# A change to a kernel

A Trainium2 kernel in Tile for eight cores. Each change is traced through the code before it is run; then its result is given, and at the end why.

## The inputs

From the reference program:

~~~python
D_MODEL = 1024
BATCH = 1
SEQ = 512
DEPTH = 1
PLE_DIM = 256
GRID_W = 64
ATTN_HEAD_DIM = 64
ATTN_HEADS = (D_MODEL // 2) // ATTN_HEAD_DIM
ATTN_KV_HEADS = ATTN_HEADS // 4
RET_HEAD_DIM = 128
RET_HEADS = (D_MODEL // 2) // RET_HEAD_DIM
ATTN_Q_W = ATTN_HEADS * ATTN_HEAD_DIM
ATTN_KV_W = ATTN_KV_HEADS * ATTN_HEAD_DIM
RET_W = RET_HEADS * RET_HEAD_DIM
IN_SPLITS = (ATTN_Q_W, ATTN_KV_W, ATTN_KV_W, RET_W, RET_W, RET_W, RET_W, D_MODEL, D_MODEL)
IN_W = ATTN_Q_W + 2 * ATTN_KV_W + 4 * RET_W + 2 * D_MODEL
D_FF = 4 * D_MODEL
Q_BLOCK = 128
RET_CHUNK = 128
ROPE_THETA = 10000.0
NORM_EPS = 1e-6
GN_EPS = 1e-5
kernel_name = "hybrid_gqa_retention_gated_encoder"
_drawn_inputs = setup_float32
def setup_float32(seed: int = 0) -> dict:
    key = jax.random.key(0)
    ks = jax.random.split(key, 20)
    f32 = jnp.float32
    def w(k, shape, fan_in):
        return jax.random.normal(k, shape, f32) * (fan_in ** -0.5)
    def gain(k, shape):
        return 1.0 + 0.05 * jax.random.normal(k, shape, f32)
    gamma0 = 1.0 - 2.0 ** (-5.0 - jnp.arange(RET_HEADS, dtype=f32))
    logit0 = jnp.log(gamma0) - jnp.log1p(-gamma0)
    decay_logit = logit0[None, None, :] + 0.05 * jax.random.normal(ks[5], (DEPTH, 2, RET_HEADS), f32)
    return {
        "x": jax.random.normal(ks[0], (BATCH, SEQ, D_MODEL), f32),
        "p": jax.random.normal(ks[1], (DEPTH, BATCH, SEQ, PLE_DIM), f32),
        "mix_norm": gain(ks[2], (DEPTH, D_MODEL)),
        "w_in": w(ks[3], (DEPTH, D_MODEL, IN_W), D_MODEL),
        "attn_q_norm": gain(ks[4], (DEPTH, ATTN_HEAD_DIM)),
        "attn_k_norm": gain(ks[6], (DEPTH, ATTN_HEAD_DIM)),
        "ret_decay_logit": decay_logit,
        "ret_norm_gain": gain(ks[7], (DEPTH, RET_W)),
        "w_attn_o": w(ks[8], (DEPTH, ATTN_Q_W, D_MODEL), ATTN_Q_W),
        "w_ret_o": w(ks[9], (DEPTH, RET_W, D_MODEL), RET_W),
        "w_out": w(ks[10], (DEPTH, D_MODEL, D_MODEL), D_MODEL),
        "mlp_norm": gain(ks[11], (DEPTH, D_MODEL)),
        "w_up": w(ks[12], (DEPTH, D_MODEL, D_FF), D_MODEL),
        "w_down": w(ks[13], (DEPTH, D_FF, D_MODEL), D_FF),
        "ple_norm": gain(ks[14], (DEPTH, D_MODEL)),
        "w_ple_gate": w(ks[15], (DEPTH, D_MODEL, D_MODEL), D_MODEL),
        "w_ple": w(ks[16], (DEPTH, PLE_DIM, D_MODEL), PLE_DIM),
        "final_norm": gain(ks[17], (D_MODEL,)),
    }
def setup_float32(seed=0):
    import zlib
    import numpy as np
    out = dict(_drawn_inputs(seed))
    spreads = {}
    factors = {'attn_q_norm': 8.0, 'attn_k_norm': 8.0, 'ret_norm_gain': 3.557, 'ple_norm': 27.29}
    for name, (base, spread) in spreads.items():
        noise = np.random.default_rng([zlib.crc32(name.encode()), seed]).standard_normal(out[name].shape)
        drawn = base * np.exp(spread * noise) if base else spread * noise
        out[name] = __import__('jax').numpy.asarray(drawn.astype(out[name].dtype))
    for name, factor in factors.items():
        out[name] = (out[name] * factor).astype(out[name].dtype)
    return out
def setup_inputs():
    return {k: jnp.asarray(v).astype(jnp.bfloat16) for k, v in setup_float32(0).items()}
~~~

## The kernel

This version passes the check below. Parts that the changes do not touch are left out, as marked.

~~~python
import ml_dtypes
import numpy as np
import concourse.bass as bass
from concourse import mybir
from concourse.kernels.custom_comms.operand import DstId, remote_transfer
from concourse.libnrt import PhysicalAddress, get_dma_mask_from_physical, logical_to_physical_core_id
G8 = [list(range(8))]
BF = mybir.dt.bfloat16
F32 = mybir.dt.float32
AF = mybir.ActivationFunctionType
ALU = mybir.AluOpType
AX = mybir.AxisListType
CORES = ("core_a", "core_b", "hbm")
def input_shard_spec():
    return {
        "p": (None, None, CORES, None),
        "w_up": (None, None, CORES),
        "w_down": (None, CORES, None),
    }
def _rope(head_dim):
    n = head_dim // 4
    freqs = (10000.0 ** (-np.arange(n, dtype=np.float32) / n)).astype(np.float32)
    row = np.repeat(np.arange(8, dtype=np.float32), 64)
    col = np.tile(np.arange(64, dtype=np.float32), 8)
    ang = np.concatenate([row[:, None] * freqs, col[:, None] * freqs], -1)
    return np.cos(ang).astype(np.float32), np.sin(ang).astype(np.float32)
def _tables():
    ca, sa = _rope(64)
    cr, sr = _rope(128)
    ta = np.stack([ca, sa], 1).reshape(4, 128, 2, 32).transpose(1, 0, 2, 3)
    tr = np.stack([cr, sr], 1)
    tk = np.zeros((2, 128, 4, 2, 64), np.float32)
    tk[0] = (tr * 128 ** -0.25).reshape(4, 128, 2, 64).transpose(1, 0, 2, 3)
    tk[1, :, :, 0] = 1.0
    off = np.zeros((2, 128, 1), np.float32)
    off[1] = 256.0
    bf = ml_dtypes.bfloat16
    return np.ascontiguousarray(ta.reshape(128, 256)), tk.reshape(256, 512).astype(bf), off.reshape(256, 1)
def kernel(tc, ins, outs):
    nc = tc.nc
    out = outs[0]
    ta_d, tk_d, off_d = [nc.inline_tensor(t, name=n) for t, n in zip(_tables(), ("tab_a", "tab_k", "tab_off"))]
    w_in = ins["w_in"]
    with tc.sbuf_pool(name="sb", bufs=1) as sb, tc.psum_pool(name="psp", bufs=8) as pp, \
            tc.manual_schedule(engines={mybir.EngineType.PE, mybir.EngineType.Activation, mybir.EngineType.DVE, mybir.EngineType.SP, mybir.EngineType.Pool}):
        SHARE = {"rl": "xn", "distl": "xn", "dn": "hT", "mA": "qa", "mB": "qb",
                 "sm": "CT", "x1p": "ST", "yf": "junk1", "sq3": "junk0", "esb": "dw", "gt": "dist", "outn": "thg", "gp": "gsl"}
        def T(shape, dt, name):
            return sb.tile(shape, dt, name=name, tag=SHARE.get(name, name))
        def PS(shape, dt, name):
            return pp.tile(shape, dt, name=name, tag="ps")
# ... lines 52 to 56 left out
        ZP = [(0, 1), (1, 1), (2, 2), (4, 2), (6, 2)]
        z_rx = [T([128, 8, n, 64], BF, f"z_rx{i}") for i, (_, n) in enumerate(ZP)]
        ZK = [(i, j) for i, (_, n) in enumerate(ZP) for j in range(n)]
        PIECES = [(0, 2), (2, 2), (4, 2), (6, 1), (7, 1)]
        m_rx = [T([128, 8, n, 64], BF, f"m_rx{i}") for i, (_, n) in enumerate(PIECES)]
        out_rx = T([128, 8, 512], BF, "out_rx")[:]
        shared = [t[:] for t in (kv_rx, qg_rx, *g_rxs, oT_rx, ry_rx, *z_rx, *m_rx)] + [out_rx]
        ones = T([128, 128], BF, "ones")
        nc.vector.memset(ones[:], 1.0)
        wz = T([128, 512], BF, "wz")
        nc.vector.memset(wz[:], 0.0)
# ... lines 68 to 70 left out
        nc.vector.memset(out_rx, 0.0)
        ident = T([128, 128], BF, "ident")
        nc.gpsimd.affine_select(out=ident[:], in_=ones[:], compare_op=ALU.is_equal, fill=0.0, base=0,
                                pattern=[[-1, 128]], channel_multiplier=1)
        xn = T([128, 4, 1024], BF, "xn")
        gn8 = T([8, 128], BF, "gn8")
        gn16 = T([16, 128], BF, "gn16")
        nc.sync.dma_start(out=gn8[0:8, :], in_=ins["mix_norm"][0, :].rearrange("(k p) -> k p", p=128))
        for t in range(4):
            (nc.sync if t == 1 else nc.scalar).dma_start(out=xn[:, t, :], in_=ins["x"][0, t * 128:(t + 1) * 128, :])
        nc.scalar.preload_act_table_set("natural_log_exp_and_others")
        ta = T([128, 4, 2, 32], F32, "ta")
# ... lines 83 to 88 left out
        nc.sync.dma_start(out=off[:], in_=off_d[bass.ds(hf * 128, 128), :])
        def wload(dst, col, n):
            nc.sync.dma_start(out=dst, in_=w_in[0, :, bass.ds(col, n)].rearrange("(k p) n -> p k n", p=128))
        wA = T([128, 8, 192], BF, "wA")
        wload(wA[:, :, 0:64], pid * 64, 64)
        wload(wA[:, :, 64:128], kvh * 64 + 512, 64)
        wload(wA[:, :, 128:192], kvh * 64 + 640, 64)
        nc.sync.dma_start(out=ta[:], in_=ta_d[:, :].rearrange("p (a b c) -> p a b c", a=4, b=2))
        nc.sync.dma_start(out=aqk[:, 0, :], in_=ins["attn_q_norm"][0, :].partition_broadcast(128))
        nc.sync.dma_start(out=aqk[:, 1, :], in_=ins["attn_k_norm"][0, :].partition_broadcast(128))
        dl = T([128, 2], BF, "dl")
        nc.sync.dma_start(out=dl[:], in_=ins["ret_decay_logit"][0, :, bass.ds(h, 1)].rearrange("a b -> (a b)").partition_broadcast(128))
        wR = T([128, 8, 128], BF, "wR")
        wload(wR[:], h * 128 + hf * 512 + 1280, 128)
# ... lines 103 to 105 left out
        wload(wQ[:], h * 128 + hf * 1536 + 768, 128)
        wG = T([128, 8, 256], BF, "wG")
        wload(wG[:], pid * 256 + 2816, 256)
        rgn = T([128, 128], BF, "rgn")
        nc.sync.dma_start(out=rgn[:], in_=ins["ret_norm_gain"][0, bass.ds(h * 128, 128)].partition_broadcast(128))
        xo = T([64, 1024], BF, "xo")
        nc.sync.dma_start(out=xo[:], in_=ins["x"][0, bass.ds(pid * 64, 64), :])
        wao = T([128, 4, 1024], BF, "wao")
        for j in range(4):
            nc.sync.dma_start(out=wao[:, j, :], in_=ins["w_attn_o"][0, :, :].rearrange("(r j p) n -> j r p n", r=8, j=4)[j])
        wro = T([128, 4, 1024], BF, "wro")
        wout = T([128, 8, 1024], BF, "wout")
        wup = T([128, 8, 512], BF, "wup")
        wdn = T([128, 4, 1024], BF, "wdn")
        wpg = T([128, 8, 1024], BF, "wpg")
        wpl = T([128, 2, 1024], BF, "wpl")
        pn = T([64, 256], BF, "pn")
        fgb = T([2, 512], BF, "fgb")
        def kload(dst, src, i, n, gate=None):
            if gate is not None:
                nc.vector.tensor_copy(out=dst[0:1, i, 0:1], in_=gate)
            nc.sync.dma_start(out=dst[:, i:i + n, :], in_=src[0, i * 128:(i + n) * 128, :].rearrange("(k p) n -> p k n", p=128))
        def load_wout(i, gate=None):
            g, hh = i // 2, i % 2
            dst = wout[:].rearrange("p (b k g) n -> p b g k n", b=2, g=2)[:, hh, g]
            if gate is not None:
                nc.vector.tensor_copy(out=dst[0:1, 0, 0:1], in_=gate)
            nc.sync.dma_start(out=dst, in_=ins["w_out"][0].rearrange("(b k g p) n -> b g p k n", b=2, g=2, p=128)[hh, g])
        nc.gpsimd.dma_start(out=fgb[:], in_=ins["final_norm"][:].rearrange("(c d) -> c d", c=2))
        for i, n in enumerate(("mlp_norm", "ple_norm")):
            nc.gpsimd.dma_start(out=gn16[i * 8:8 + i * 8, :], in_=ins[n][0, :].rearrange("(k p) -> k p", p=128))
        mhalf = T([128, 64], F32, "mhalf")
        nc.gpsimd.memset(mhalf[:], -0.5)
        def rsqrt_pool(dst, src, n, p=128):
            nc.gpsimd.tensor_tensor(out=dst, in0=src, in1=mhalf[0:p, 0:n], op=ALU.pow)
        def rsqrt_act(dst, src, scale):
            nc.scalar.activation(out=dst, in_=src, func=AF.Ln, scale=scale, bias=eps[:, 0:1])
            nc.scalar.activation(out=dst, in_=dst, func=AF.Exp, scale=-0.5)
        dist = T([128, 640], F32, "dist")
        nc.gpsimd.iota(dist[:], pattern=[[1, 640]], base=-384, channel_multiplier=-1, allow_small_or_imprecise_dtypes=True)
        vv = T([128, 4, 65], BF, "vv")
        nc.gpsimd.memset(vv[:, :, 64:65], 1.0)
        qkT = T([65, 2, 512], BF, "qkT")
        nc.gpsimd.memset(qkT[64:65, 1, :], 1.0)
        def warm(n):
            pw = PS([128, 512], F32, "warm_ps")
            for i in range(n):
                nc.tensor.matmul(pw[:], ones[:], wz[:], start=True, stop=True)
        warm(7)
        with tc.collective(replica_groups=G8, shared_outs=shared, sems=6 + 5 + len(PIECES) + 4) as cc:
            sems = list(cc.sems)
            def send(dst, src, **kw):
                s = sems.pop(0)
                inc = cc.remote_dma_broadcast_einops(dst, src, remote_sem=s, **kw)
                cc.wait_inc(s, inc, acquire=[dst])
            def p2p(acquire, inc, targets):
                sem = sems.pop(0)
                for arm in tc.SwitchCoreId([mybir.EngineType.Pool], n=512):
                    rank = arm.logical % 8
                    transfers = []
                    todo = targets(rank)
                    for i, (r, dst, src) in enumerate(todo):
                        to = logical_to_physical_core_id(arm.logical - rank + r, arm.node_id_4, trn_type="TRN2")
                        pa = PhysicalAddress.from_phys(to)
# ... lines 170 to 172 left out
                        mask = sum(1 << e for e in free[i * w:i * w + w])
                        transfers.append(remote_transfer(dst_ids=[DstId(rid=pa.rid, pnc=pa.pnc)], dma_engine_mask=mask, remote_sem=sem.sem, src=src, dst=dst))
                    cc.remote_dma_fused(transfers)
                cc.wait_inc(sem, inc, acquire=[acquire])
            QUARTER = [(slice(c * 64, c * 64 + 64), slice(e * 256, e * 256 + 256)) for e in range(2) for c in range(2)]
            def gather0(dst, src):
                four = [sems.pop(0) for _ in range(4)]
                for arm in tc.SwitchCoreId([mybir.EngineType.Pool], n=512):
# ... lines 181 to 185 left out
                    for i, sem in enumerate(four):
                        c2, ch = QUARTER[i]
                        cc.remote_dma(dst[c2, rank, ch], src[c2, ch], remote_sem=sem, pid=pa.pnc, routing_id=pa.rid, dma_engine_mask=mask)
                    if rank == 0:
                        for i, sem in enumerate(four):
                            c2, ch = QUARTER[i]
                            cc.wait_inc(sem, 64, acquire=[dst[c2, :, ch]])
            gf = T([128, 24], F32, "gf")
            gps = PS([128, 8], BF, "gps")
            nc.tensor.transpose(gps[:], gn8[0:8, :], ident[0:8, 0:8])
            nc.vector.tensor_copy(out=gf[:, 0:8], in_=gps[:])
            ss1 = T([128, 4], F32, "ss1")
# ... lines 198 to 200 left out
            def sq_act(t):
                nc.scalar.activation(out=junk[0][:], in_=xn[:, t, :], func=AF.Square, accum_out=ss1[:, t:t + 1])
            def sq_dve(t):
                nc.vector.scalar_tensor_tensor(out=junk[1][:], in0=xn[:, t, :], scalar=1.0, in1=xn[:, t, :], op0=ALU.mult,
                                               op1=ALU.mult, accum_out=ss1[:, t:t + 1])
            def rst(t):
                if t == 2:
                    nc.scalar.activation(out=rstd1[:, t:t + 1], in_=ss1[:, t:t + 1], func=AF.Ln, bias=eps[:, 1:2])
                    nc.scalar.activation(out=rstd1[:, t:t + 1], in_=rstd1[:, t:t + 1], func=AF.Exp, scale=-0.5)
                else:
                    nc.gpsimd.tensor_scalar(out=rstd1[:, t:t + 1], in0=ss1[:, t:t + 1], scalar1=1024e-6, scalar2=None, op0=ALU.add)
                    rsqrt_pool(rstd1[:, t:t + 1], rstd1[:, t:t + 1], 1)
            dgx = T([128, 4, 128], BF, "dgx")
            def scl(t):
                (nc.gpsimd if t < 2 else nc.vector).tensor_scalar(out=dgx[:, t], in0=ident[:], scalar1=rstd1[:, t:t + 1], scalar2=32.0, op0=ALU.mult, op1=ALU.mult)
            psX = {}
            def xT(t):
                for b in range(2):
                    ps = psX[t, b] = PS([128, 4, 128], F32, "xT_ps")
                    for k in range(4):
                        kt = b * 4 + k
                        nc.tensor.matmul(ps[:, k], xn[:, t, kt * 128:(kt + 1) * 128], dgx[:, t], start=True, stop=True)
            def xD(t):
                nc.vector.tensor_tensor(out=hT[:, 0:4, t * 128:(t + 1) * 128], in0=psX[t, 0][:], in1=gf[:, 0:4].unsqueeze(2).broadcast_to([128, 4, 128]), op=ALU.mult)
            def xA(t):
                for kt in range(4, 8):
                    nc.scalar.activation(out=hT[:, kt, t * 128:(t + 1) * 128], in_=psX[t, 1][:, kt - 4], func=AF.Copy, scale=gf[:, kt:kt + 1])
# ... lines 228 to 250 left out
            CT = T([128, 4, 2, 64], F32, "CT")
            ST = T([128, 4, 2, 64], F32, "ST")
            def tabA():
                b4 = lambda ap: ap.unsqueeze(1).broadcast_to([128, 4, 2, 32])
                g1, g2 = b4(aqk[:, :, 0:32]), b4(aqk[:, :, 32:64])
                tt = lambda i: ta[:, :, i, :].unsqueeze(2).broadcast_to([128, 4, 2, 32])
                nc.gpsimd.tensor_tensor(out=CT[:, :, :, 0:32], in0=tt(0), in1=g1, op=ALU.mult)
                nc.gpsimd.tensor_tensor(out=CT[:, :, :, 32:64], in0=tt(0), in1=g2, op=ALU.mult)
                nc.gpsimd.tensor_tensor(out=ST[:, :, :, 32:64], in0=tt(1), in1=g1, op=ALU.mult)
            def tabB():
                for i in range(2):
                    nc.vector.scalar_tensor_tensor(out=ST[:, :, i, 0:32], in0=ta[:, :, 1, :], scalar=-1.0, in1=aqk[:, i, 32:64].unsqueeze(1).broadcast_to([128, 4, 32]),
                                                   op0=ALU.mult, op1=ALU.mult)
# ... lines 264 to 271 left out
            def projA(t):
                if t % 2 == 0:
                    psA[t // 2] = PS([128, 2, 192], F32, "A_ps")
                for kt in range(8):
                    nc.tensor.matmul(psA[t // 2][:, t % 2], hT[:, kt, t * 128:(t + 1) * 128], wA[:, kt, :], start=(kt == 0), stop=(kt == 7))
            def qkA(hh):
                return psA[hh][:, :, 0:128].rearrange("p t (a d) -> p t a d", a=2)
            def statA(hh):
                nc.scalar.activation(out=sqj[:, hh * 2:hh * 2 + 2], in_=qkA(hh), func=AF.Square)
            def sumA(hh):
                s2 = slice(hh * 2, hh * 2 + 2)
                nc.vector.tensor_reduce(out=ssq[:, s2], in_=sqj[:, s2], axis=AX.X, op=ALU.add)
            def normA(hh):
                s2 = slice(hh * 2, hh * 2 + 2)
                rsqrt_act(rqk[:, s2], ssq[:, s2], 1.0 / 64)
                nc.vector.tensor_tensor(out=qn[:, s2], in0=qkA(hh), in1=rqk[:, s2].unsqueeze(3).broadcast_to([128, 2, 2, 64]), op=ALU.mult)
            def evacV(hh):
                nc.scalar.copy(out=vv[:, hh * 2:hh * 2 + 2, 0:64], in_=psA[hh][:, :, 128:192])
            def ropeA(hh):
                s2 = slice(hh * 2, hh * 2 + 2)
                nc.vector.tensor_tensor(out=qa[:, s2], in0=qn[:, s2], in1=CT[:, s2], op=ALU.mult)
                nc.vector.tensor_tensor(out=qb[:, s2, :, 0:32], in0=qn[:, s2, :, 32:64], in1=ST[:, s2, :, 0:32], op=ALU.mult)
                nc.vector.tensor_tensor(out=qb[:, s2, :, 32:64], in0=qn[:, s2, :, 0:32], in1=ST[:, s2, :, 32:64], op=ALU.mult)
                nc.vector.tensor_tensor(out=qr[:, s2], in0=qa[:, s2], in1=qb[:, s2], op=ALU.add)
            def transA(hh):
                pt = PS([64, 2, 256], BF, "qkT_ps")
                for t2 in range(2):
                    t = hh * 2 + t2
                    for a in range(2):
                        nc.tensor.transpose(pt[:, a, t2 * 128:(t2 + 1) * 128], qr[:, t, a, :], ident[:])
                nc.vector.tensor_copy(out=qkT[0:64, :, hh * 256:(hh + 1) * 256], in_=pt[:])
            rkf = T([128, 2, 4, 128], BF, "rkf")
            ka = T([128, 2, 128], BF, "ka")
            kb = T([128, 2, 128], BF, "kb")
            kx = T([128, 2, 4, 128], BF, "kx")
            def rope128(dst, a, b, src, tab, n, eng):
                half = lambda ap, i: ap[:, :, i * 64:(i + 1) * 64]
                c2 = tab[:, :, 0, :].unsqueeze(2).broadcast_to([128, n, 2, 64])
                eng.tensor_tensor(out=a.rearrange("p t (a d) -> p t a d", a=2), in0=src.rearrange("p t (a d) -> p t a d", a=2), in1=c2, op=ALU.mult)
                eng.tensor_tensor(out=half(b, 0), in0=half(src, 1), in1=tab[:, :, 1, :], op=ALU.mult)
                eng.tensor_tensor(out=half(b, 1), in0=half(src, 0), in1=tab[:, :, 1, :], op=ALU.mult)
                eng.tensor_tensor(out=half(dst, 0), in0=half(a, 0), in1=half(b, 0), op=ALU.subtract)
                eng.tensor_tensor(out=half(dst, 1), in0=half(a, 1), in1=half(b, 1), op=ALU.add)
            psK = {}
            def projK(a, t):
                if t % 2 == 0:
                    psK[a, t // 2] = PS([128, 2, 128], F32, "K_ps")
                w = (wR, wQ)[a]
                for kt in range(8):
                    nc.tensor.matmul(psK[a, t // 2][:, t % 2], hT[:, kt, t * 128:(t + 1) * 128], w[:, kt, :], start=(kt == 0), stop=(kt == 7))
            def evacK(a, hh):
                s2 = slice(hh * 2, hh * 2 + 2)
                nc.scalar.copy(out=rkf[:, a, s2], in_=psK[a, hh][:])
            kap = T([128, 2, 128], BF, "kap")
            kbp = T([128, 2, 128], BF, "kbp")
            def ropeK(a, hh, pool=False):
                s2 = slice(hh * 2, hh * 2 + 2)
                if pool:
                    rope128(kx[:, a, s2], kap[:], kbp[:], rkf[:, a, s2], tkb[:, s2], 2, nc.gpsimd)
                else:
                    rope128(kx[:, a, s2], ka[:], kb[:], rkf[:, a, s2], tkb[:, s2], 2, nc.vector)
            def shareK():
                p2p(kv_rx[:], 16, lambda rank: [(r, kv_rx[:, rank % 2], kx[:, 0]) for r in (rank, rank ^ 1)])
            def shareQ():
                p2p(qg_rx[:], 16, lambda rank: [(r, qg_rx[:, rank % 2], kx[:, 1, r % 2 * 2:r % 2 * 2 + 2]) for r in (rank, rank ^ 1)])
            kT = T([128, 512], BF, "kT")
            def transK():
                pk = [PS([128, 256], BF, "rkT_ps") for _ in range(2)]
                for jt in range(4):
                    nc.tensor.transpose(pk[jt // 2][:, jt % 2 * 128:(jt % 2 + 1) * 128], kv_rx[:, 0, jt], ident[:])
                nc.vector.tensor_copy(out=kT[:, 0:256], in_=pk[0][:])
                nc.scalar.copy(out=kT[:, 256:512], in_=pk[1][:])
            negm = T([128, 4], BF, "negm")
            PT = T([128, 4, 512], BF, "PT")
            psS = {}
            def scoreS(t):
                psS[t] = PS([128, 512], F32, "S_ps")
                nc.tensor.matmul(psS[t][:], qkT[0:64, 0, t * 128:(t + 1) * 128], qkT[0:64, 1, :], start=True, stop=True)
            def maxS(t):
                nc.vector.tensor_reduce(out=negm[:, t:t + 1], in_=psS[t][:], axis=AX.X, op=ALU.max, negate=True)
            def rowmax(hh):
                psm = PS([1, 256], F32, "m_ps")
                for t2 in range(2):
                    t = hh * 2 + t2
                    nc.tensor.matmul(psm[:, t2 * 128:(t2 + 1) * 128], negm[:, t:t + 1], ident[:], start=True, stop=True)
                nc.scalar.copy(out=qkT[64:65, 0, hh * 256:hh * 256 + 256], in_=psm[:])
            def scoreT(hh):
                cols = slice(hh * 256, hh * 256 + 256)
                for k2 in range(2):
                    ps = PS([128, 2, 256], F32, "ST_ps")
                    for k1 in range(2):
                        kt = k2 * 2 + k1
                        nc.tensor.matmul(ps[:, k1, :], qkT[:, 1, kt * 128:(kt + 1) * 128], qkT[:, 0, cols], start=True, stop=True)
                    nc.scalar.activation(out=PT[:, k2 * 2:k2 * 2 + 2, cols], in_=ps[:], func=AF.Exp, scale=0.125)
            rec = T([128, 4], F32, "rec")
            on = T([128, 4, 64], BF, "on")
            def pv(hh):
                pso = PS([128, 2, 65], F32, "o_ps")
                for t2 in range(2):
                    t = hh * 2 + t2
                    for kt in range(4):
                        nc.tensor.matmul(pso[:, t2, :], PT[:, kt, t * 128:(t + 1) * 128], vv[:, kt, :], start=(kt == 0), stop=(kt == 3))
                s2 = slice(hh * 2, hh * 2 + 2)
                nc.vector.reciprocal(out=rec[:, s2], in_=pso[:, :, 64])
                for t2 in range(2):
                    t = hh * 2 + t2
                    nc.scalar.activation(out=on[:, t, :], in_=pso[:, t2, 0:64], func=AF.Copy, scale=rec[:, t:t + 1])
            oT = T([64, 512], BF, "oT")
            def transO():
                pst = PS([64, 512], BF, "oT_ps")
                for t in range(4):
                    nc.tensor.transpose(pst[:, t * 128:(t + 1) * 128], on[:, t, :], ident[:])
                nc.scalar.copy(out=oT[:], in_=pst[:])
                send(oT_rx[:], oT[:], rearrange="R (j p) (S f) -> S (R p) j f", sizes={"j": 4, "p": 16})
            da = T([128, 2], F32, "da")
# ... lines 387 to 391 left out
            def decay_m():
                nc.gpsimd.tensor_scalar(out=cst[:, 0:1], in0=off[:], scalar1=-1.0, scalar2=None, op0=ALU.mult)
                nc.gpsimd.tensor_scalar(out=dm[:], in0=dist[:], scalar1=cst[:, 0:1], scalar2=None, op0=ALU.min)
            def decay1():
                nc.gpsimd.tensor_tensor(out=dw[:], in0=dm[:], in1=cst[:, 1:2].broadcast_to([128, 640]), op=ALU.mult)
            def decay_a():
                nc.scalar.activation(out=da[:], in_=dl[:], func=AF.Abs)
                nc.scalar.activation(out=da[:], in_=da[:], func=AF.Exp, scale=-1.0)
                nc.scalar.activation(out=da[:], in_=da[:], func=AF.Ln, bias=1.0)
            def decay():
                nc.vector.scalar_tensor_tensor(out=lg[:], in0=dl[:], scalar=0.0, in1=da[:], op0=ALU.min, op1=ALU.subtract)
                nc.vector.scalar_tensor_tensor(out=cst[:, 1:2], in0=lg[:, 0:1], scalar=-1.0, in1=lg[:, 1:2], op0=ALU.mult, op1=ALU.subtract)
                nc.vector.tensor_tensor(out=cst[:, 2:3], in0=cst[:, 0:1], in1=lg[:, 1:2], op=ALU.mult)
            rgnh = T([128, 128], F32, "rgnh")
            distl = T([128, 640], F32, "distl")
            def distlf():
                nc.scalar.activation(out=distl[:], in_=dist[:], func=AF.Copy, scale=lg[:, 0:1])
            def decay2():
                nc.gpsimd.tensor_tensor(out=dw[:], in0=distl[:], in1=dw[:], op=ALU.add)
            def decay_exp():
                nc.scalar.activation(out=Dm[:], in_=dw[:], func=AF.Exp, bias=cst[:, 2:3])
            rqT = T([128, 256], BF, "rqT")
            def transQ():
                pq = PS([128, 256], BF, "rqT_ps")
                for it in range(2):
                    nc.tensor.transpose(pq[:, it * 128:(it + 1) * 128], qg_rx[:, 0, it], ident[:])
                nc.vector.tensor_copy(out=rqT[:], in_=pq[:])
            RS = T([128, 4, 256], BF, "RS")
            def scoreR(j2):
                ps = PS([128, 2, 256], F32, "R_ps")
                for j in range(2):
                    jt = j2 * 2 + j
                    nc.tensor.matmul(ps[:, j, :], kT[:, jt * 128:(jt + 1) * 128], rqT[:], start=True, stop=True)
                for j in range(2):
                    jt = j2 * 2 + j
                    nc.vector.tensor_tensor(out=RS[:, jt, :], in0=ps[:, j, :], in1=Dm[:, 384 - jt * 128:640 - jt * 128], op=ALU.mult)
            bst = T([128, 2, 6], F32, "bst")
            mv = T([128, 2, 2], F32, "mv")
            vr = T([128, 2], F32, "vr")
            grs = T([128, 2], F32, "grs")
            thg = T([128, 2, 128], F32, "thg")
            gsl = T([128, 2, 128], F32, "gsl")
            ryn = T([128, 2, 128], BF, "ryn")
            ryT = T([128, 256], BF, "ryT")
            rgh = T([128, 2, 128], F32, "rgh")
            def silu_a():
                nc.gpsimd.tensor_tensor(out=rgh[:], in0=qg_rx[:, 1], in1=rgnh[:].unsqueeze(1).broadcast_to([128, 2, 128]), op=ALU.mult)
            def silu_b():
                nc.scalar.activation(out=thg[:], in_=qg_rx[:, 1], func=AF.Tanh, scale=0.5)
            def silu_c():
                nc.gpsimd.tensor_tensor(out=gsl[:], in0=thg[:], in1=rgh[:], op=ALU.mult)
                nc.gpsimd.tensor_tensor(out=gsl[:], in0=gsl[:], in1=rgh[:], op=ALU.add)
            psY = []
            def retY():
                psy = PS([128, 2, 128], F32, "y_ps")
                psY.append(psy)
                for it in range(2):
                    for jt in range(4):
                        nc.tensor.matmul(psy[:, it, :], RS[:, jt, it * 128:(it + 1) * 128], kv_rx[:, 1, jt], start=(jt == 0), stop=(jt == 3))
            def retS():
                psy = psY[0]
                for it in range(2):
                    nc.vector.bn_stats(out=bst[:, it, :], in_=psy[:, it, :])
                for it in range(2):
                    nc.vector.bn_aggr(out=mv[:, it, :], in_=bst[:, it, :])
                nc.vector.tensor_scalar(out=vr[:], in0=mv[:, :, 1], scalar1=1e-5, scalar2=None, op0=ALU.add)
                rsqrt_pool(grs[:], vr[:], 2)
            dgy = T([128, 2, 128], BF, "dgy")
            def retN():
                psy = psY[0]
                for it in range(2):
                    nc.vector.scalar_tensor_tensor(out=ryn[:, it, :], in0=psy[:, it, :], scalar=mv[:, it, 0:1], in1=gsl[:, it, :],
                                                   op0=ALU.subtract, op1=ALU.mult)
            def retD():
                for it in range(2):
                    nc.vector.tensor_scalar(out=dgy[:, it, :], in0=ident[:], scalar1=grs[:, it:it + 1], scalar2=None, op0=ALU.mult)
            def transY():
                psyt = PS([128, 256], F32, "yT_ps")
                for it in range(2):
                    nc.tensor.matmul(psyt[:, it * 128:(it + 1) * 128], ryn[:, it, :], dgy[:, it, :], start=True, stop=True)
                nc.vector.tensor_copy(out=ryT[:], in_=psyt[:])
                p2p(ry_rx[:], 12, lambda rank: [(rank % 2 * 4 + s, ry_rx[:, rank // 2], ryT[:, s * 64:s * 64 + 64]) for s in range(4)])
            tg = T([128, 2, 512], BF, "tg")
            ev = lambda ap, g: ap.rearrange("p (a b) f -> p a b f", b=2)[:, :, g, :]
            psG = [None, None]
            def sendG(g):
                send(g_rxs[g][:], tg[:, g, :], rearrange="R p (S f) -> S p R f")
            def projG(g, k0, k1):
                if k0 == 0:
                    psG[g] = PS([128, 512], F32, "G_ps")
                ps = psG[g]
                for kt in range(k0, k1):
                    nc.tensor.matmul(ps[:], wG[:, kt, g * 128:(g + 1) * 128], hT[:, kt, :], start=(kt == 0), stop=(kt == 7))
            def gateT(g):
                nc.scalar.activation(out=tg[:, g, :], in_=psG[g][:], func=AF.Tanh, scale=0.5)
                sendG(g)
            def gps2():
                gp = PS([128, 16], BF, "gps2")
                nc.tensor.transpose(gp[:], gn16[:], ident[0:16, 0:16])
                nc.vector.tensor_copy(out=gf[:, 8:24], in_=gp[:])
            tabA()
# ... lines 493 to 496 left out
            xD(3)
            projA(1)
            decay_a()
            tabB()
            decay()
            decay1()
            projA(2)
            statA(0)
            sumA(0)
            projA(3)
            statA(1)
            normA(0)
            sumA(1)
            ropeA(0)
            for t in range(4):
                projK(0, t)
            evacK(0, 0)
            normA(1)
            evacK(0, 1)
            nc.scalar.preload_act_table_set("exp_and_others")
            ropeK(0, 0, pool=True)
            ropeK(0, 1, pool=True)
            projK(1, 0)
            projK(1, 1)
            ropeA(1)
            gps2()
            transA(0)
            projK(1, 2)
            projK(1, 3)
            shareK()
            kload(wro, ins["w_ret_o"], 0, 1, kx[0:1, 0, 3, 0:1])
            evacK(1, 0)
            evacK(1, 1)
            evacV(0)
            evacV(1)
            distlf()
            transA(1)
            ropeK(1, 0)
            ropeK(1, 1)
            shareQ()
            decay2()
            kload(wro, ins["w_ret_o"], 1, 1, kx[0:1, 1, 3, 0:1])
            kload(wro, ins["w_ret_o"], 2, 2)
            for i in range(2):
                load_wout(i)
            nc.gpsimd.tensor_scalar(out=rgnh[:], in0=rgn[:], scalar1=0.5, scalar2=None, op0=ALU.mult)
            projG(0, 0, 4)
            scoreS(0)
            scoreS(1)
            scoreS(2)
            scoreS(3)
            maxS(0)
            maxS(1)
            projG(0, 4, 8)
            transK()
            maxS(2)
            rowmax(0)
            scoreT(0)
            maxS(3)
            decay_exp()
            transQ()
            silu_a()
            scoreR(0)
            scoreR(1)
            rowmax(1)
            scoreT(1)
            silu_b()
            silu_c()
            projG(1, 0, 4)
            retY()
            retS()
            gateT(0)
            pv(0)
            pv(1)
            projG(1, 4, 8)
            retN()
            retD()
            transY()
            gateT(1)
            transO()
            ident2 = T([128, 128], BF, "ident2")
            nc.gpsimd.tensor_scalar(out=ident2[:], in0=ident[:], scalar1=2.0, scalar2=None, op0=ALU.mult)
            half = T([2, 128], BF, "half")
            nc.gpsimd.affine_select(out=half[:], in_=ones[0:2, :], compare_op=ALU.is_ge, fill=0.0, base=0, pattern=[[1, 128]], channel_multiplier=-64)
            nc.gpsimd.affine_select(out=half[:], in_=half[:], compare_op=ALU.is_ge, fill=0.0, base=63, pattern=[[-1, 128]], channel_multiplier=64)
            pair = T([128, 128], F32, "pair")
            for a in range(2):
                nc.gpsimd.tensor_copy(out=pair[:, a * 64:a * 64 + 64], in_=ident[:, 0:64])
                nc.gpsimd.tensor_tensor(out=pair[:, a * 64:a * 64 + 64], in0=pair[:, a * 64:a * 64 + 64], in1=ident[:, 64:128], op=ALU.add)
            load_wout(2, ryT[0:1, 0:1])
            load_wout(3)
            kload(wup, ins["w_up"], 0, 4)
            pxo = PS([128, 8, 64], BF, "xoT_ps")
            for kt in range(8):
                nc.tensor.transpose(pxo[:, kt, :], xo[:, kt * 128:(kt + 1) * 128], ident[0:64, 0:64])
            warm(3)
            xoT = T([128, 8, 64], BF, "xoT")
            nc.scalar.copy(out=xoT[:], in_=pxo[:])
            mg = T([128, 8, 64], BF, "mg")
            mA = T([128, 8, 64], BF, "mA")
            mB = T([128, 2, 4, 64], BF, "mB")
            pr = [PS([128, 4, 64], F32, f"Br_ps{i}") for i in range(2)]
            pa = [PS([128, 4, 64], F32, f"Ba_ps{i}") for i in range(2)]
            kload(wpl, ins["w_ple"], 0, 1)
            nc.sync.dma_start(out=pn[:], in_=ins["p"][0, 0, :, :])
            warm(1)
            for g in range(2):
                for m4 in range(4):
                    m = m4 * 2 + g
                    for kt in range(4):
                        nc.tensor.matmul(pr[g][:, m4, :], wro[:, kt, m * 128:(m + 1) * 128],
                                         ry_rx[:, kt, :], start=(kt == 0), stop=(kt == 3))
                for m4 in range(4):
                    m = m4 * 2 + g
                    for kt in range(4):
                        nc.tensor.matmul(pa[g][:, m4, :], wao[:, kt, m * 128:(m + 1) * 128], oT_rx[:, kt, :], start=(kt == 0), stop=(kt == 3))
                nc.vector.scalar_tensor_tensor(out=mB[:, g], in0=g_rxs[g][:, 4:8], scalar=1.0, in1=pr[g][:], op0=ALU.add, op1=ALU.mult)
                nc.vector.scalar_tensor_tensor(out=ev(mA[:], g), in0=g_rxs[g][:, 0:4], scalar=1.0, in1=pa[g][:], op0=ALU.add, op1=ALU.mult)
                nc.vector.tensor_tensor(out=ev(mg[:], g), in0=ev(mA[:], g), in1=mB[:, g], op=ALU.add)
            gh = T([128, 8], F32, "gh")
            nc.vector.tensor_scalar(out=gh[:], in0=gf[:, 8:16], scalar1=0.5, scalar2=None, op0=ALU.mult)
            pc = [PS([128, 2, 64], F32, f"C_ps{i}") for i in range(4)]
            z = T([128, 8, 64], BF, "z")
            x1 = T([128, 8, 64], F32, "x1")
            sq1 = T([128, 8, 64], BF, "sq1")
            for m in range(8):
                nc.tensor.matmul(pc[m // 2][:, m % 2, :], ident2[:], xoT[:, m, :], start=(m % 2 == 0), stop=False)
            for k4 in range(2):
                for m in range(8):
                    for kt in range(k4, 8, 2):
                        nc.tensor.matmul(pc[m // 2][:, m % 2, :], wout[:, kt, m * 128:(m + 1) * 128], mg[:, kt, :], start=False, stop=(kt == 7 and m % 2 == 1))
                    if k4 == 1 and m % 2 == 1:
                        i = m // 2
                        nc.vector.tensor_tensor(out=z[:, m - 1:m + 1, :], in0=pc[i][:], in1=gh[:, m - 1:m + 1].unsqueeze(2).broadcast_to([128, 2, 64]), op=ALU.mult)
                        for j, (m0, n) in enumerate(ZP):
                            if m0 in (m - 1, m):
                                send(z_rx[j][:], z[:, m0:m0 + n], repeat="R p k f -> S p R k f")
            for i in range(4):
                sl = slice(i * 2, i * 2 + 2)
                nc.scalar.activation(out=sq1[:, sl], in_=pc[i][:], func=AF.Square, scale=0.5)
                nc.scalar.mul(out=x1[:, sl], in_=pc[i][:], mul=0.5)
            kload(wup, ins["w_up"], 4, 4, z[0:1, 7, 0:1])
            for i in range(2):
                kload(wdn, ins["w_down"], i * 2, 2)
            for i in range(4):
                kload(wpg, ins["w_ple_gate"], i * 2, 2, z[0:1, 7, 0:1])
            kload(wpl, ins["w_ple"], 1, 1, z[0:1, 7, 0:1])
            r1sq = T([128, 64], F32, "r1sq")
            def stat1():
                ps1 = PS([128, 64], F32, "ss1_ps")
                for kt in range(8):
                    nc.tensor.matmul(ps1[:], ones[:], sq1[:, kt, :], start=(kt == 0), stop=(kt == 7))
                nc.vector.tensor_scalar(out=r1sq[:], in0=ps1[:], scalar1=1.0 / 1024, scalar2=1e-6, op0=ALU.mult, op1=ALU.add)
                nc.vector.reciprocal(out=r1sq[:], in_=r1sq[:])
            pu = [PS([128, 512], F32, f"u_ps{d}") for d in range(4)]
            uT = T([128, 4, 512], BF, "uT")
            rl = T([128, 4, 512], F32, "rl")
            def up(k2, d):
                for kt in k2:
                    i, j = ZK[kt]
                    nc.tensor.matmul(pu[d][:].rearrange("p (r f) -> p r f", r=8), wup[:, kt, d * 128:(d + 1) * 128], z_rx[i][:, :, j, :],
                                     start=(kt == 0), stop=(kt == 7))
            def relu2(d):
                nc.scalar.activation(out=rl[:, d, :], in_=pu[d][:], func=AF.Relu)
                nc.vector.tensor_tensor(out=uT[:, d, :], in0=rl[:, d, :], in1=rl[:, d, :], op=ALU.mult)
# ... lines 662 to 672 left out
            def scaleG(kt):
                nc.vector.tensor_scalar(out=wpg[:, kt, :], in0=wpg[:, kt, :], scalar1=gf[:, 16 + kt:17 + kt], scalar2=None, op0=ALU.mult)
            z2 = T([128, 8, 64], BF, "z2")
            sq2 = T([128, 8, 64], BF, "sq2")
            sm = T([128, 8, 64], F32, "sm")
            x1p = T([128, 8, 64], F32, "x1p")
            dn = T([128, 8, 512], BF, "dn")
            psD = [None] * 8
            def down(m, ds):
                if psD[m] is None:
                    psD[m] = PS([128, 512], F32, "d_ps")
                ps = psD[m]
                for d in ds:
                    nc.tensor.matmul(ps[:], wdn[:, d, m * 128:(m + 1) * 128], uT[:, d, :], start=(d == 0), stop=(d == 3))
                if ds[-1] == 3:
                    nc.scalar.copy(out=dn[:, m, :], in_=ps[:])
            def sendD(i):
                m0, n = PIECES[i]
                send(m_rx[i][:], dn[:, m0:m0 + n, :], rearrange="R p m (S f) -> S p R m f")
            pe_ = PS([128, 8, 64], F32, "E_ps")
            ps2 = PS([64, 1], F32, "ss2_ps")
            def reduce(i):
# ... lines 695 to 697 left out
                if i < 3:
                    nc.vector.tensor_reduce(out=sm[:, sl], in_=m_rx[i][:].rearrange("p r m f -> p m f r"), axis=AX.X, op=ALU.add)
                    nc.vector.tensor_tensor(out=sm[:, sl], in0=sm[:, sl], in1=r1b, op=ALU.mult)
                else:
                    ps = PS([128, n, 64], F32, "rs_ps")
                    for r in range(8):
                        nc.tensor.matmul(ps[:], ident[:], m_rx[i][:, r], start=(r == 0), stop=(r == 7))
                    nc.vector.tensor_tensor(out=sm[:, sl], in0=ps[:], in1=r1b, op=ALU.mult)
                nc.vector.tensor_tensor(out=z2[:, sl], in0=sm[:, sl], in1=x1[:, sl], op=ALU.add)
            def reduceA(i):
                m0, n = PIECES[i]
                sl = slice(m0, m0 + n)
                nc.scalar.activation(out=sq2[:, sl], in_=z2[:, sl], func=AF.Square)
            def gateE(i):
                m0, n = PIECES[i]
                for kt in range(m0, m0 + n):
                    for m in range(8):
                        nc.tensor.matmul(pe_[:, m, :], wpg[:, kt, m * 128:(m + 1) * 128], z2[:, kt, :], start=(kt == 0 and m == 0), stop=(kt == 7 and m == 7))
            def sumE(i):
                m0, n = PIECES[i]
                for kt in range(m0, m0 + n):
                    nc.tensor.matmul(ps2[:], sq2[:, kt, :], ones[:, 0:1], start=(kt == 0), stop=(kt == 7))
            pleh = T([128, 8, 64], BF, "pleh")
            fg32 = T([128, 512], BF, "fg32")
            def fgain():
                psf = PS([128, 512], F32, "fg_ps")
                nc.tensor.matmul(psf[:], half[:], fgb[:], start=True, stop=True)
                nc.scalar.mul(out=fg32[:], in_=psf[:], mul=32.0)
            def ple():
                ppt = PS([128, 2, 64], BF, "pT_ps")
                for kt in range(2):
                    nc.tensor.transpose(ppt[:, kt, :], pn[:, kt * 128:(kt + 1) * 128], ident[0:64, 0:64])
                pT = T([128, 2, 64], BF, "pT")
                nc.scalar.copy(out=pT[:], in_=ppt[:])
                return pT
            def ple2(pT):
                ppl = PS([128, 8, 64], F32, "ple_ps")
                for m in range(8):
                    for kt in range(2):
                        nc.tensor.matmul(ppl[:, m, :], wpl[:, kt, m * 128:(m + 1) * 128], pT[:, kt, :], start=(kt == 0), stop=(kt == 1))
                nc.scalar.mul(out=pleh[:], in_=ppl[:], mul=0.5)
            def addP():
                nc.gpsimd.tensor_tensor(out=x1p[:], in0=x1[:], in1=pleh[:], op=ALU.add)
            ALL = (0, 1, 2, 3)
# ... lines 742 to 836 left out
~~~

## The check

Each version is built for the chip and then run in the instruction-level simulator with its race detector on. The run must end, and the outputs must be finite and agree with the reference within bounds. A version can fail by a data race, a semaphore race, a deadlock, NaN or inf, wrong values, a read of memory that it has not written, or a refusal by the build. The simulator fills memory that was never written with NaN and refuses most reads of bytes that still belong to an earlier tile. Tile gives a tile its slot at its first write; tiles of one tag take their slots in the order in which the code first writes them, while other ready work may be reordered; a deadlock over slots is found when the kernel is built.

## Change 1, to the kernel above

~~~diff
--- before.py
+++ after.py
@@ -121,9 +121,9 @@
         wpl = T([128, 2, 1024], BF, "wpl")
         pn = T([64, 256], BF, "pn")
         fgb = T([2, 512], BF, "fgb")
-        def kload(dst, src, i, n, gate=None):
+        def kload(dst, src, i, n, gate=None, eng=nc.vector):
             if gate is not None:
-                nc.vector.tensor_copy(out=dst[0:1, i, 0:1], in_=gate)
+                eng.tensor_copy(out=dst[0:1, i, 0:1], in_=gate)
             nc.sync.dma_start(out=dst[:, i:i + n, :], in_=src[0, i * 128:(i + n) * 128, :].rearrange("(k p) n -> p k n", p=128))
         def load_wout(i, gate=None):
             g, hh = i // 2, i % 2
@@ -147,6 +147,8 @@
         nc.gpsimd.memset(vv[:, :, 64:65], 1.0)
         qkT = T([65, 2, 512], BF, "qkT")
         nc.gpsimd.memset(qkT[64:65, 1, :], 1.0)
+        ident2 = T([128, 128], BF, "ident2")
+        nc.gpsimd.tensor_scalar(out=ident2[:], in0=ident[:], scalar1=2.0, scalar2=None, op0=ALU.mult)
         def warm(n):
             pw = PS([128, 512], F32, "warm_ps")
             for i in range(n):
@@ -299,7 +301,10 @@
                     t = hh * 2 + t2
                     for a in range(2):
                         nc.tensor.transpose(pt[:, a, t2 * 128:(t2 + 1) * 128], qr[:, t, a, :], ident[:])
-                nc.vector.tensor_copy(out=qkT[0:64, :, hh * 256:(hh + 1) * 256], in_=pt[:])
+                if hh == 0:
+                    nc.vector.tensor_copy(out=qkT[0:64, :, hh * 256:(hh + 1) * 256], in_=pt[:])
+                else:
+                    nc.scalar.copy(out=qkT[0:64, :, hh * 256:(hh + 1) * 256], in_=pt[:])
             rkf = T([128, 2, 4, 128], BF, "rkf")
             ka = T([128, 2, 128], BF, "ka")
             kb = T([128, 2, 128], BF, "kb")
@@ -339,7 +344,7 @@
                 pk = [PS([128, 256], BF, "rkT_ps") for _ in range(2)]
                 for jt in range(4):
                     nc.tensor.transpose(pk[jt // 2][:, jt % 2 * 128:(jt % 2 + 1) * 128], kv_rx[:, 0, jt], ident[:])
-                nc.vector.tensor_copy(out=kT[:, 0:256], in_=pk[0][:])
+                nc.scalar.copy(out=kT[:, 0:256], in_=pk[0][:])
                 nc.scalar.copy(out=kT[:, 256:512], in_=pk[1][:])
             negm = T([128, 4], BF, "negm")
             PT = T([128, 4, 512], BF, "PT")
@@ -415,7 +420,7 @@
                 pq = PS([128, 256], BF, "rqT_ps")
                 for it in range(2):
                     nc.tensor.transpose(pq[:, it * 128:(it + 1) * 128], qg_rx[:, 0, it], ident[:])
-                nc.vector.tensor_copy(out=rqT[:], in_=pq[:])
+                nc.scalar.copy(out=rqT[:], in_=pq[:])
             RS = T([128, 4, 256], BF, "RS")
             def scoreR(j2):
                 ps = PS([128, 2, 256], F32, "R_ps")
@@ -512,32 +517,32 @@
                 projK(0, t)
             evacK(0, 0)
             normA(1)
+            distlf()
             evacK(0, 1)
             nc.scalar.preload_act_table_set("exp_and_others")
             ropeK(0, 0, pool=True)
-            ropeK(0, 1, pool=True)
+            decay2()
             projK(1, 0)
             projK(1, 1)
             ropeA(1)
-            gps2()
-            transA(0)
             projK(1, 2)
             projK(1, 3)
+            transA(0)
+            kload(wro, ins["w_ret_o"], 0, 2)
+            ropeK(0, 1)
             shareK()
-            kload(wro, ins["w_ret_o"], 0, 1, kx[0:1, 0, 3, 0:1])
             evacK(1, 0)
             evacK(1, 1)
-            evacV(0)
-            evacV(1)
-            distlf()
             transA(1)
             ropeK(1, 0)
             ropeK(1, 1)
+            kload(wro, ins["w_ret_o"], 2, 1, kx[0:1, 0, 3, 0:1], nc.gpsimd)
             shareQ()
-            decay2()
-            kload(wro, ins["w_ret_o"], 1, 1, kx[0:1, 1, 3, 0:1])
-            kload(wro, ins["w_ret_o"], 2, 2)
-            for i in range(2):
+            evacV(0)
+            evacV(1)
+            decay_exp()
+            kload(wro, ins["w_ret_o"], 3, 1, kx[0:1, 1, 3, 0:1], nc.gpsimd)
+            for i in range(3):
                 load_wout(i)
             nc.gpsimd.tensor_scalar(out=rgnh[:], in0=rgn[:], scalar1=0.5, scalar2=None, op0=ALU.mult)
             projG(0, 0, 4)
@@ -547,21 +552,21 @@
             scoreS(3)
             maxS(0)
             maxS(1)
+            transK()
             projG(0, 4, 8)
-            transK()
             maxS(2)
+            maxS(3)
+            gps2()
             rowmax(0)
             scoreT(0)
-            maxS(3)
-            decay_exp()
             transQ()
             silu_a()
+            silu_b()
+            silu_c()
             scoreR(0)
             scoreR(1)
             rowmax(1)
             scoreT(1)
-            silu_b()
-            silu_c()
             projG(1, 0, 4)
             retY()
             retS()
@@ -572,19 +577,9 @@
             retN()
             retD()
             transY()
+            transO()
             gateT(1)
-            transO()
-            ident2 = T([128, 128], BF, "ident2")
-            nc.gpsimd.tensor_scalar(out=ident2[:], in0=ident[:], scalar1=2.0, scalar2=None, op0=ALU.mult)
-            half = T([2, 128], BF, "half")
-            nc.gpsimd.affine_select(out=half[:], in_=ones[0:2, :], compare_op=ALU.is_ge, fill=0.0, base=0, pattern=[[1, 128]], channel_multiplier=-64)
-            nc.gpsimd.affine_select(out=half[:], in_=half[:], compare_op=ALU.is_ge, fill=0.0, base=63, pattern=[[-1, 128]], channel_multiplier=64)
-            pair = T([128, 128], F32, "pair")
-            for a in range(2):
-                nc.gpsimd.tensor_copy(out=pair[:, a * 64:a * 64 + 64], in_=ident[:, 0:64])
-                nc.gpsimd.tensor_tensor(out=pair[:, a * 64:a * 64 + 64], in0=pair[:, a * 64:a * 64 + 64], in1=ident[:, 64:128], op=ALU.add)
-            load_wout(2, ryT[0:1, 0:1])
-            load_wout(3)
+            load_wout(3, ryT[0:1, 0:1])
             kload(wup, ins["w_up"], 0, 4)
             pxo = PS([128, 8, 64], BF, "xoT_ps")
             for kt in range(8):
@@ -635,6 +630,13 @@
                 sl = slice(i * 2, i * 2 + 2)
                 nc.scalar.activation(out=sq1[:, sl], in_=pc[i][:], func=AF.Square, scale=0.5)
                 nc.scalar.mul(out=x1[:, sl], in_=pc[i][:], mul=0.5)
+            half = T([2, 128], BF, "half")
+            nc.gpsimd.affine_select(out=half[:], in_=ones[0:2, :], compare_op=ALU.is_ge, fill=0.0, base=0, pattern=[[1, 128]], channel_multiplier=-64)
+            nc.gpsimd.affine_select(out=half[:], in_=half[:], compare_op=ALU.is_ge, fill=0.0, base=63, pattern=[[-1, 128]], channel_multiplier=64)
+            pair = T([128, 128], F32, "pair")
+            for a in range(2):
+                nc.gpsimd.tensor_copy(out=pair[:, a * 64:a * 64 + 64], in_=ident[:, 0:64])
+                nc.gpsimd.tensor_tensor(out=pair[:, a * 64:a * 64 + 64], in0=pair[:, a * 64:a * 64 + 64], in1=ident[:, 64:128], op=ALU.add)
             kload(wup, ins["w_up"], 4, 4, z[0:1, 7, 0:1])
             for i in range(2):
                 kload(wdn, ins["w_down"], i * 2, 2)
~~~

### Trace

1. The hunks in order.
- `kload` gains `eng=nc.vector`; the gate copy runs on that engine.
- `ident2` moves up to follow the `qkT` memset (Pool, SBUF).
- `transA(1)` evacuates through ScalarE; `transA(0)` stays on VectorE.
- `kT[:, 0:256]` and `rqT` evacuate through ScalarE.
- Main order: `distlf`, `decay2` and `decay_exp` move earlier (tags `xn`, `dw`); `ropeK(0, 1)` goes from Pool to VectorE (`ka`, `kb` for `kap`, `kbp`); `transA(0)`, `gps2` and `evacV` move later; the `wro` loads become rows 0-1, 2, 3; `load_wout(2)` loses its gate.
- `transK`, `maxS(3)`, `silu_b` and `silu_c` move earlier.
- `transO` precedes `gateT(1)` (semaphore pops); `half` and `pair` move after the `x1` loop.

2. `kload` operands. The call `kload(wro, ins["w_ret_o"], 2, 1, kx[0:1, 0, 3, 0:1], nc.gpsimd)` binds `i=2, n=1, gate, eng` by position. The copy is [1,1] bf16, SBUF to SBUF, from partition 0 to `wro[0:1, 2, 0:1]`. The Trainium skill's GPSIMD page bars only PSUM, and neither operand is there. `kx[:, 0, 3]` is written by `ropeK(0, 1)`, whose `s2` is 2:4, above this call. For row 3 the gate `kx[0:1, 1, 3, 0:1]` comes from `ropeK(1, 1)`, also above. The DMA then overwrites the gate's element, a write after write inside one tile that Tile orders. Rows covered: 0-1, 2, 3, so all four are filled before the `pr` matmuls.

3. `wout`. `load_wout(i)` for i = 0, 1, 2 gives (g,hh) = (0,0), (0,1), (1,0); the gated i=3 gives (1,1). All quarters are loaded once. The gate `ryT[0:1, 0:1]` is written in `transY`, which precedes it. Closed.

4. `ident2`, `half`, `pair`. `ident2` reads `ident`, written by `affine_select` long before, and is first read by the `pc` matmuls. `half` and `pair` have no reader in the printed lines between the old and new places: the `Br`, `Ba` and `C` sections use `ident2`, `xoT`, `mg`, `wout`. `half` is read in `fgain`, defined later; the reader of `pair` is in lines left out, none of which lie between the old and the new place. The `half` inside `rope128` is a local lambda. No new tag appears, so space is unchanged.

5. Does `distl` evict `xn` too early? `distl` takes the `xn` slot (2560 of 8192 bytes per partition). The printed readers of `xn` are the squares and `xT` matmuls. The `xD(3)` call stands after the left-out lines and consumes `psX[3, 0]`, so `xT(3)` was issued before it; `distlf` comes after `projA(3)`, `projK` and `normA(1)`, which need `hT` complete. Its release therefore depends only on earlier instructions. `dist` comes from the iota and `lg` from `decay()`, both earlier. The next owner, `rl`, is written in `relu2`, after `decay2` has read `distl`.

6. The decay chain. Pool runs `decay1` (writes `dw`), later `ropeK(0, 0, pool=True)`, then `decay2`: `dw = distl + dw`. ScalarE runs `distlf` before it and `decay_exp` after it. `decay_exp` stands after `shareQ`, needs `dw` and `cst[:, 2:3]`, and waits only for earlier Pool and VectorE work. `esb` shares `dw` but its writer is not among these lines. `Dm` is read in `scoreR`, later.

7. Activation tables. `distlf` is Copy, which the skill's ScalarE page calls filler in every set. `decay_exp` and `silu_b` come after `preload_act_table_set("exp_and_others")`; the same page lists exp and tanh there. The Ln in `normA(1)` stays before the preload. Closed.

8. Is PSUM oversubscribed by the later `evacV`? Eight slots; each tile lives from first write to last reader in code order.
- After `projA(3)`: A0, A1.
- `projK(0, 0..3)`: K00, K01, live 4; `evacK(0, *)` drops to 2.
- `projK(1, 0..3)`: K10, K11, live 4.
- `transA(0)`: live 5, back to 4 after its copy.
- `evacK(1, *)`: 2; `transA(1)`: 3, then 2; `evacV`: 0.
- `projG(0, 0, 4)`: G0; four `S_ps`: live 5.
- `maxS(0)`, `maxS(1)` leave 3; `transK` adds two: 5, back to 3; `maxS(2)`, `maxS(3)`: 1.
- `gps2` makes 2, then 1; `rowmax(0)` the same; `scoreT(0)`, `transQ` and `scoreR` each add at most two to G0.
- `projG(1, 0, 4)`, `retY`: G0, G1, y = 3; `pv` adds up to two.
- `transY` and `transO` with G1 open: at most 4.
No first write needs a slot whose last reader stands below it, even if every `xT_ps` tile were still draining, since those readers all stand earlier.

9. New ScalarE reads of PSUM. `pt` is [64, 2, 256] bf16 = 1024 bytes, `pk` and `pq` 512 bytes. ScalarE may read PSUM in any dtype at element alignment; the outputs are bf16 in SBUF. Shapes: `qkT[0:64, :, 256:512]` is [64,2,256]; `kT[:, 0:256]` and `rqT` are [128,256]. PE wrote the whole tiles before, and Tile orders PE against ScalarE on a bank. `qkT` row 64 columns come from `rowmax` and the memset, disjoint from rows 0:64.

10. `ropeK(0, 1)` on VectorE. It writes `ka`, `kb`, then `kx[:, 0, 2:4]`, reading `rkf[:, 0, 2:4]` from `evacK(0, 1)`. `ropeK(1, 0)` and `ropeK(1, 1)` reuse `ka`, `kb` on the same engine, with tile tracking of the reuse. `shareK` follows and sends `kx[:, 0]`, now with halves from two engines, each an earlier tracked write. The later writes go to `kx[:, 1]`, disjoint from the bytes in flight. The `p2p` body is partly left out; its source and destination expressions are unchanged.

11. Moved reads. `qkA` is read by `statA`, `normA`, and `psA[..., 128:192]` by `evacV`; nothing rewrites those banks before. `vv` is read first in `pv`, after both `evacV`. `gps2` fills `gf[:, 8:24]`, first printed read in `gh`, far below. `silu_b` and `silu_c` need `qg_rx[:, 1]`, acquired in `shareQ`, and `rgh` from `silu_a`; `gsl` is read in `retN`. `transA(0)` still precedes `scoreS`, and `maxS(t)` precedes each `rowmax`.

12. Can the queues or semaphores cross? `transO` pops its semaphore before `sendG(1)` now; one pop per send, same total, same order on every core, so sender and waiter still agree. `transO` needs `on` from `pv`, not `gateT(1)`. Pool issues `shareK`, the gate copy, `shareQ`, the next gate copy, then `silu_a`: no send stands behind a wait for data a peer sends only after needing that send. `silu_c` waits for ScalarE's `silu_b`, which waits only for `shareQ` arrivals, and `shareQ` is issued earlier on every core.

13. Weighing. Every moved read still has its writer above it and every slot reuse its last reader above it. The riskiest new access is `distlf` writing into the `xn` slot; it is closed by the `xT` matmuls all standing before `xD(3)`. Next is the late `evacV`, closed by a peak of 5 slots out of 8. The remaining risk lies in left-out lines of `p2p` and the tail. The forecast is a pass.

Verdict before the run: it passes the check (chance of passing: 91 in 100).

### Result

The version passed the check.

## Why change 1 passed

A near version read memory that it had not written, or went out of bounds:

~~~text
concourse.bass_interp.WorkerFailure: Worker process crashed during simulation: 2 (exit code 1), 3 (exit code 1), 4 (exit code 1), 5 (exit code 1), 6 (exit code 1), 7 (exit code 1), 8 (exit code 1)
Worker 2 raised RuntimeError: Attempt to read data for sbuf tensor gf_202 (id: 55) accessed memory that's uninitialized
(The other workers' errors are in this exception's `raised`, and on stderr.)
~~~

From that version to this one:

~~~diff
--- before.py
+++ after.py
@@ -557,4 +557,5 @@
             maxS(2)
             maxS(3)
+            gps2()
             rowmax(0)
             scoreT(0)
~~~

`gf` is [128, 24] and has two writers in the printed code. The early transpose of `gn8` fills `gf[:, 0:8]`; `gps2` fills the rest with `nc.vector.tensor_copy(out=gf[:, 8:24], in_=gp[:])`. The change takes `gps2()` out of its place before `transA(0)` and puts it back after `maxS(3)`. That call is the only printed writer of columns 8 to 23.

The near version differs by that one line. Without it `gps2` is defined and never called, and the run stopped with "sbuf tensor gf_202 ... accessed memory that's uninitialized". The message names no instruction. The read is likely `in0=gf[:, 8:16]` in `gh`, the first printed reader of those columns; `scaleG` reads columns 16 and up further down. That a version can fail by a read of memory that it has not written is the check's own rule.

In the passing version the call stands well above `gh`. Its input `gn16` is loaded by the two `nc.gpsimd.dma_start` calls much earlier, and its PSUM tile joins only `G0` in the pool of 8. The other moves keep writer above reader too: `ident2` before the `pc` matmuls, `evacV` before `pv`, `decay_exp` before `scoreR`.

The trace in hindsight. Step 11 decided it: "`gps2` fills `gf[:, 8:24]`, first printed read in `gh`, far below". The near run confirms that this call is needed. Step 13 ranked `distlf` in the `xn` slot and the late `evacV` as the riskiest accesses, while the near version broke for want of the `gps2()` call.

The recounts hold: 2560 and 8192 bytes in step 5, 1024 and 512 bytes in step 9, a peak of 5 PSUM slots in step 8. Steps 4 (the reader of `pair`), 5 (the `xT` calls) and 10 (`p2p`) rested partly on left-out lines. The pass settles those doubts for the simulator; a chip run is not run.

To carry over. When a change moves a helper's call in a reordered sequence, check that the call is still made once and above the first reader of each column range it alone writes; a definition left in place writes nothing.
